# A change to a kernel

A Trainium2 kernel in raw Bass. Each change is traced through the code before it is run; then its result is given, and at the end why.

## The inputs

From the reference program:

~~~python
D_MODEL = 1024
BATCH = 1
SEQ = 128
DEPTH = 2
DEC_BATCH = 1
DEC_SEQ = 256
PAST_LEN = 128
GRID_W = 64
CHUNK = 128
EPS = 1e-6
A_GROUPS = 8
A_GROUP_DIM = 64
A_WIDTH = A_GROUPS * A_GROUP_DIM
B_HEADS = 8
B_QK_DIM = 64
B_V_DIM = 2 * B_QK_DIM
B_QK_WIDTH = B_HEADS * 2 * B_QK_DIM
B_WIDTH = B_HEADS * B_V_DIM
ROPE_THETA = 10000.0
ROPE_AXIS_DIM = B_QK_DIM // 2
ROPE_FREQS = ROPE_AXIS_DIM // 2
C_GROUPS = 4
C_GROUP_DIM = 128
C_WIDTH = C_GROUPS * C_GROUP_DIM
N_BRANCHES = 3
SPLIT_SIZES = (A_WIDTH, A_WIDTH, B_QK_WIDTH, B_QK_WIDTH, B_WIDTH, C_WIDTH, N_BRANCHES * D_MODEL)
IN_COLS = A_WIDTH * 2 + B_QK_WIDTH * 2 + B_WIDTH + C_WIDTH + N_BRANCHES * D_MODEL
N_EXPERTS = 16
N_EXPERT_GROUPS = 4
EXPERTS_PER_GROUP = N_EXPERTS // N_EXPERT_GROUPS
TOP_K = 2
D_EXPERT = 512
kernel_name = "hybrid_flow_prefix_diffattn_gmlp_fnet_moe"
_drawn_inputs = setup_inputs
def setup_inputs(seed: int = 0) -> dict:
    key = jax.random.key(seed)
    ks = iter(jax.random.split(key, 40))
    f32 = jnp.float32
    def nrm(shape, scale=1.0):
        return jax.random.normal(next(ks), shape, f32) * scale
    D = D_MODEL
    return {
        'x_prompt': nrm((BATCH, SEQ, D)),
        'x_sample': nrm((DEC_BATCH, DEC_SEQ, D)),
        'cache_k': nrm((DEC_BATCH, DEPTH, PAST_LEN, B_HEADS, 2 * B_QK_DIM)),
        'cache_v': nrm((DEC_BATCH, DEPTH, PAST_LEN, B_HEADS, B_V_DIM)),
        'c': nrm((DEC_BATCH, D)),
        'c_ctx': nrm((D,)),
        'w_mod': nrm((DEPTH, D, 6 * D), 0.1 * D ** -0.5),
        'b_mod': nrm((DEPTH, 6 * D), 0.02),
        'norm1_w': 1.0 + nrm((DEPTH, D), 0.02),
        'norm2_w': 1.0 + nrm((DEPTH, D), 0.02),
        'w_in': nrm((DEPTH, D, IN_COLS), D ** -0.5),
        'a_norm_w': 1.0 + nrm((DEPTH, A_WIDTH), 0.02),
        'a_w_s': nrm((DEPTH, A_GROUPS, CHUNK, CHUNK), CHUNK ** -0.5),
        'a_b_s': 1.0 + nrm((DEPTH, A_GROUPS, CHUNK), 0.1),
        'q_norm_w': 1.0 + nrm((DEPTH, B_QK_DIM), 0.02),
        'k_norm_w': 1.0 + nrm((DEPTH, B_QK_DIM), 0.02),
        'lambda_qk': nrm((DEPTH, 4, B_QK_DIM), 0.1),
        'subln_w': 1.0 + nrm((DEPTH, B_V_DIM), 0.02),
        'w_br_a': nrm((DEPTH, A_WIDTH, D), A_WIDTH ** -0.5),
        'w_br_b': nrm((DEPTH, B_WIDTH, D), B_WIDTH ** -0.5),
        'w_br_c': nrm((DEPTH, C_WIDTH, D), C_WIDTH ** -0.5),
        'w_out': nrm((DEPTH, D, D), D ** -0.5),
        'router_w': nrm((D, N_EXPERTS), D ** -0.5),
        'router_b': nrm((N_EXPERTS,), 0.01),
        'w_e_gate': nrm((DEPTH, N_EXPERTS, D, D_EXPERT), D ** -0.5),
        'w_e_up': nrm((DEPTH, N_EXPERTS, D, D_EXPERT), D ** -0.5),
        'w_e_down': nrm((DEPTH, N_EXPERTS, D_EXPERT, D), D_EXPERT ** -0.5),
    }
def setup_inputs(seed=0):
    import zlib
    import numpy as np
    out = dict(_drawn_inputs(seed))
    spreads = {}
    factors = {'cache_k': 3.346,
     'cache_v': 2.938,
     'norm1_w': 2.834,
     'norm2_w': 8.0,
     'a_norm_w': 8.0,
     'a_b_s': 8.0,
     'q_norm_w': 8.0,
     'k_norm_w': 2.8,
     'lambda_qk': 8.0,
     'subln_w': 8.0,
     'router_b': 6.254}
    for name, (base, spread) in spreads.items():
        noise = np.random.default_rng([zlib.crc32(name.encode()), seed]).standard_normal(out[name].shape)
        drawn = base * np.exp(spread * noise) if base else spread * noise
        out[name] = __import__('jax').numpy.asarray(drawn.astype(out[name].dtype))
    for name, factor in factors.items():
        out[name] = (out[name] * factor).astype(out[name].dtype)
    return out
~~~

## The kernel

This version passes the check below. Parts that the changes do not touch are left out, as marked.

~~~python
import math
import concourse.bass as bass
from concourse import mybir
F32 = mybir.dt.float32
F32R = mybir.dt.float32r
I32 = mybir.dt.int32
ACT = mybir.ActivationFunctionType
ALU = mybir.AluOpType
AX = mybir.AxisListType
P = 128
DEPTH = 2
D = 1024
NT = 3
T = NT * P
KD = D // P
W = 512
# ... lines 17 to 21 left out
NE = 16
EG = 4
RAW = 6
RING = 3
RING_MOE = 6
# ... lines 27 to 33 left out
W_IN_ORDER = [2, 3, 8, 4, 5, 1, 0, 6, 7]
BRANCHES = [("a", 0, 4), ("c", 2, 4), ("b", 1, 8)]
PAIRS_W_IN = 4 * len(W_IN_ORDER)
PAIRS_BR = sum(2 * (4 + s // 2) for _, _, s in BRANCHES)
# ... lines 38 to 44 stand in the diff
        USES.append(("gate", _g, _h, 4))
        USES.append(("br", _name, _h, _s // 2))
USES += [("gate", BRANCHES[2][1], h, 4) for h in range(2)]
USES += [("br", "b", h, 4) for h in range(2)]
# ... lines 49 to 53 left out
def lay_stream():
# ... lines 55 to 57 left out
    def add_pairs(names):
        for name in names:
            chunks.append(("pair", len(low)))
# ... lines 61 to 77 left out
CHUNKS, LOW, _DENSE, _MOE = lay_stream()
DENSE0, DENSE_CHUNK0 = [p for p, _ in _DENSE], [c for _, c in _DENSE]
MOE0, MOE_CHUNK0 = [p for p, _ in _MOE], [c for _, c in _MOE]
# ... lines 81 to 113 left out
R_MERGED = R_YB + HEADS
R_NORM2 = R_MERGED + KD
R_LOGITS = R_NORM2 + KD
R_BACK = R_LOGITS + 1
# ... lines 118 to 124 stand in the diff
    full_even=KD, full_odd=KD, hT_hi=2 * KD, hT_ready=2 * KD,
    aux_ready=AUX_ROUNDS, aux_free=AUX_ROUNDS,
    in_evac=N_IN, gate_evac=3 * 6, br_evac=3 * 6, out_evac=2,
    v_sumsq=1, v_meansq=1, v_root=1, vn_done=1, ya_tok=1, ya_hi=4, ya_ready=4,
# ... lines 129 to 137 left out
    pick_ready=NE, idx_acc=NE, idx_ready=NE, pickT_ready=NE, X_acc=NE + 1, xe_hi=NE + 1, xe_ready=NE + 1,
    gathered0=16 * NE // 2, gathered1=16 * NE // 2, silu_done=NE,
    a_done=NE, eT_acc=NE, eT_hi=NE, eT_ready=NE, out_hi=NE, out_ready=NE,
# ... lines 141 to 149 left out
def build(nc, io):
    sems = {}
    def sem(name):
        if name not in sems:
            sems[name] = nc.alloc_semaphore(name)
        return sems[name]
    def at(name, l, k):
        return l * PER[name] + CREDIT.get(name, 0) + k
    top = [(nc.sbuf_base + 63) // 64 * 64]
    def place(name, shape, dt, offset=None):
# ... lines 160 to 169 left out
    raw = place("raw", [P, RAW, 2, W], F32)
# ... lines 171 to 177 left out
    wxh = place("wxh", [P, RING_MOE, 2, W], F32R, wh_at)
    wxl = place("wxl", [P, RING_MOE, 2, W], F32R, wl_at)
# ... lines 180 to 222 left out
    xeT = place("xeT", [P, 2, 2, KD, P], F32R, r_ya + 8192)
    xeT1 = place("xeT1", [P, 2, KD, P], F32R, r_uv)
    eaT = place("eaT", [P, 2, 4, P], F32R, r_uv + 8192)
# ... lines 226 to 231 left out
    oes = [place("oe_even", [P, 2, D], F32R, r_ya), place("oe_odd", [P, 2, D], F32R, r_z)]
    oe = oes[0]
    sg = place("sg", [P, W], F32, r_kc)
    ae = place("ae", [P, W], F32, r_kc + 2048)
# ... lines 236 to 244 left out
    slot_gate = place("slot_gate", [P, 4], F32)
# ... lines 246 to 278 left out
    ps = nc.alloc_psum_tensor("ps", [P, 8, W], F32)
# ... lines 280 to 284 left out
    w_eg = io["w_e_gate"].rearrange("l e k n -> (l e k) n")
    w_eu = io["w_e_up"].rearrange("l e k n -> (l e k) n")
    w_ed = io["w_e_down"].rearrange("l e k n -> (l e k) n")
# ... lines 288 to 313 left out
    def is_expert(e, n):
        return isinstance(e, int) and e == n
    landed = [sem(f"chunk_landed{i}") for i in range(RAW)]
    def landed_at(c):
        return 16 * (c // RAW + 1)
    def released(c):
        kind, which = CHUNKS[c]
        return dict([LOW[which]]) if kind == "pair" else {"mod_used": MOD_COUNT[which]}
    def use_end(l, u):
        return DENSE0[l] + sum(use[3] for use in USES[:u + 1])
    CHUNKS_EXPERT = PAIRS_EXPERT
    def used_at(l, e, q):
        return e * PAIRS_EXPERT + (MOE0[l] + q + 1)
    def lo_at(l, e, q):
        if q < 0:
            q, e = q + PAIRS_EXPERT, e - 1
        name, value = LOW[MOE0[l] + q]
        per = sum(1 for i in range(PAIRS_EXPERT) if (i in POOL_Q) == (name == "lo_pool"))
        return name, e * per + value
    def expert_chunk(l, e, j):
        c = MOE_CHUNK0[l] + j
        return c % RAW, e * (16 * (CHUNKS_EXPERT // RAW)) + landed_at(c)
    def sync_program(sp):
        def split(l, e, j):
            name, value = lo_at(l, e, j)
            sp.wait_ge(sem(name), value)
# ... lines 340 to 349 left out
        def small_loads(l):
# ... lines 351 to 358 left out
            for dst, src in rows:
                sp.dma_start(dst, src).then_inc(sem("small_in"), 16)
            for dst, src in ((dft_lat, io["t_dft_lat"]), (dft_pr, io["t_dft_pr"]), (dft_ch, io["t_dft_ch"])):
                sp.dma_start(dst[tuple([slice(None)] * len(dst.shape))], src).then_inc(sem("dft_in"), 16)
        for n in MOD_FRONT:
            for half in range(2):
                if MOD_CHUNK[0, n, half] == RAW:
                    for t in range(NT):
                        src = io["x_prompt"][0, :, :] if t == 0 else io["x_sample"][0, (t - 1) * P:t * P, :]
                        sp.dma_start(x[:, t, :], src).then_inc(sem("x_in"), 16)
                load_mod(0, n, half)
        for l in range(DEPTH):
            p = DENSE0[l]
            for kind, which, half, pairs in USES:
                for k in range(pairs):
                    c = PAIR_CHUNK[p]
                    if kind == "in":
                        load(c, w_in, l * D + 2 * P * k, which * W)
                    elif kind == "gate":
                        load(c, w_in, l * D + 2 * P * k, IN_COLS - 3 * D + which * D + half * W)
                    elif kind == "br":
                        load(c, w_br[which], l * pairs * 2 * P + 2 * P * k, half * W)
                    else:
                        load(c, w_out, l * D + 2 * P * k, half * W)
                    p += 1
                    if p == DENSE0[l] + RAW:
                        if l == 0:
                            for dst, src in const_loads():
                                sp.dma_start(dst, src).then_inc(sem("const_in"), 16)
                        else:
                            sp.wait_ge(sem("x_ready"), at("x_ready", l, 0))
                        small_loads(l)
            for b in beside_router(l):
# ... lines 392 to 412 stand in the diff
                    sp.wait_ge(sem(f"over_dve{l}"), over_at("dve", e, b, OVER_DVE["pick"] if i == 0 else OVER_DVE[f"c{i - 1}"]))
                    src = (w_eg, w_eg, w_eu, w_eu, w_ed, w_ed)[i]
                    row = (l * NE + e) * (D if i < 4 else W) + (i % 2 * W if i < 4 else 0)
                    col = 0 if i < 4 else (i % 2) * W
                    sp.dma_start(raw[:, 0:2, :, :].rearrange("p c k n -> p (c k) n"), src[bass.ds(row, 4 * P), col:col + W].rearrange("(k p) n -> p k n", p=P)
                                 ).then_inc(sem(f"over_dma{l}"), 16)
            second_pass(sp, l, turn)
        for t in range(NT):
            sp.wait_ge(sem("x_ready"), at("x_ready", DEPTH - 1, t + 1))
            dst = io["y_prompt"][0, :, :] if t == 0 else io["y_sample"][0, (t - 1) * P:t * P, :]
            sp.dma_start(dst, x[:, t, :]).then_inc(sem("y_out"), 16)
        sp.wait_ge(sem("y_out"), 16 * NT)
    def tensor_program(pe):
        T3 = ((0, 0), (0, 1), (1, 0))
        def mm3(out, act_hl, w_hl, start, stop):
            for n, (i, j) in enumerate(T3):
                ins = pe.matmul(out, act_hl[i], w_hl[j], start=start and n == 0, stop=stop and n == 2)
            return ins
        def wait_pair(p):
            pe.wait_ge(sem(LOW[p][0]), LOW[p][1])
        def transpose(out, in_, **kw):
            n = in_.shape[0]
            return pe.transpose(out, in_, ident[0:n, 0:n])
# ... lines 436 to 438 left out
        def mod_part(l, n, half, bank):
            if in_own_buffer(l, n, half):
                slot, count = own_slot(l, n, half)
                pe.wait_ge(sem(f"own_landed{slot}"), 16 * count)
                w = own[slot]
            else:
                c = MOD_CHUNK[l, n, half]
                for i in range(2):
                    pe.wait_ge(landed[(c + i) % RAW], landed_at(c + i))
# ... lines 448 to 466 left out
        def gates_before(l, n, g):
            return 2 * GATE_BLOCKS.index((l, n)) + g
# ... lines 469 to 480 left out
        def block_gate(blocks, n, g, bank=2):
            i = [m for _, m in blocks].index(n)
            l = blocks[i][0]
            pe.wait_ge(sem("gate_done"), gates_before(l, n, g))
            spread_gate(l, n, i % 2, bank, g)
# ... lines 486 to 496 left out
        for l in range(DEPTH):
# ... lines 498 to 567 left out
                        last.then_inc(sem("pair_used"), 1)
# ... lines 569 to 584 left out
                    last.then_inc(sem("pair_used"), 1)
# ... lines 586 to 592 left out
                pe.sem_inc(sem("pair_used"), 2)
# ... lines 594 to 630 left out
                    pe.wait_ge(sem("gate_done"), gates_before(l, 4, 1))
                    spread_gate(l, 5, 1, 0, 1)
                elif p == 67:
                    pe.wait_ge(sem("gate_done"), gates_before(l, 5, 2))
# ... lines 635 to 778 left out
            blocks = beside_router(l)
            more = l + 1 < DEPTH
# ... lines 781 to 868 left out
            def token_sums(e, k, out):
                pe.wait_ge(sem("pick_ready"), at("pick_ready", l, 1) + e)
                for t in range(NT):
                    last = pe.matmul(out, pick[:, k % 2, t, :], tokens_r[:, t, :], start=t == 0, stop=t == NT - 1)
                last.then_inc(sem("idx_acc"), 1)
            def rows_landed(e, k):
                pe.wait_ge(sem(f"gathered{k % 2}"), (e - k % 2) * 8 + at(f"gathered{k % 2}", l, 16))
            def turn_rows(k, half, bank):
                for i in range(4):
                    last = transpose(ps[:, bank, i * P:(i + 1) * P], xg[:, k % 2, half * W + i * P:half * W + (i + 1) * P])
                return last
            def combine(count, c, parts):
                t, half = c // 2, c % 2
                if not (isinstance(count, int) and count < 2):
                    pe.wait_ge(sem("comb_done"), at("comb_done", l, -1) + count)
                for n, odd in enumerate(parts):
                    for s in range(2):
# ... lines 886 to 942 stand in the diff
            if more:
                part(11, 0)
                block_gate(blocks, 10, 1)
            pe.wait_ge(sem("slot_done"), at("slot_done", l, 1))
            rows_landed(0, 0)
            for half in range(2):
                turn_rows(0, half, 3 + half).then_inc(sem("X_acc"), 1)
            if more:
                part(11, 1)
                pe.wait_ge(sem("gate_done"), gates_before(l, 11, 0))
            else:
# ... lines 954 to 964 stand in the diff
                def wait_dve(k):
                    pe.wait_ge(over_dve, over_at("dve", e, b, k))
                def chunk(i):
                    wait_dve(OVER_DVE[f"c{i}"])
                    for k in range(4):
                        s = (xeT1 if i < 4 else eaT)
                        j = k + (4 * (i % 2) if i < 4 else 0)
                        last = mm3(ps[:, (2, 2, 3, 3, 4, 5)[i], :], (s[:, 0, j, :], s[:, 1, j, :]),
# ... lines 973 to 991 left out
                for c in range(6):
                    wait_dve(OVER_DVE["out_lo"] if c < 2 else OVER_DVE["part"] + c - 2)
# ... lines 994 to 998 left out
    def scalar_program(act):
        chain = Chain(act, "act_chain")
        link = chain.link
        def hi(p):
            c = PAIR_CHUNK[p]
            act.wait_ge(landed[c % RAW], landed_at(c))
            if p >= RING:
                act.wait_ge(sem("pair_used"), p - RING + 1)
            act.activation(wh[:, p % RING, :, :], raw[:, c % RAW, :, :], ACT.Copy
                           ).then_inc(sem("hi_done"), 1)
# ... lines 1009 to 1026 left out
        def gate_row(l, n, bank, g):
            act.wait_ge(sem("gate_acc"), 2 * GATE_BLOCKS.index((l, n)) + g + 1)
            act.activation(gbc[:, n // 10, g, (n % 2) * W:(n % 2 + 1) * W], ps[:, bank, :], ACT.Copy
                           ).then_inc(sem("gate_done"), 1)
# ... lines 1031 to 1047 left out
        for dst, src in first_loads():
# ... lines 1049 to 1057 left out
        for l in range(DEPTH):
# ... lines 1059 to 1098 left out
            def norm_full(which, r0, k):
# ... lines 1100 to 1103 left out
                for g, c in ((0, slice(0, P)), (1, slice(P, T))):
                    ins = act.activation(full[:, 1, c], ps[:, 6 + (r0 + k) % 2, c], ACT.Identity,
                                         scale=scl[:, which, k, g:g + 1], bias=shf[:, which, k, g:g + 1])
# ... lines 1107 to 1120 left out
            def evac(u):
                kind, which, half, _ = USES[u]
                act.wait_ge(sem("pair_used"), use_end(l, u))
                base = bank_of(u)
                src = ps[:, base:base + NT, :]
# ... lines 1126 to 1257 left out
            def exps(h, i):
                t = (1, 0, 2)[i]
                act.wait_ge(sem("score_max"), at("score_max", l, 3 * h + max(i, 1) + 1))
                for m in range(MAPS):
                    if t == 0:
                        out, src = e0[h % 2][:, m, :], ps[:, 4 + m, T:4 * P]
                    else:
                        out, src = e12[h % 2][:, t - 1, m, :], ps[:, (4 if t == 1 else 6) + m, 0:T]
# ... lines 1266 to 1288 left out
                    act.wait_ge(sem("pair_used"), use_end(l, AFTER - 1))
# ... lines 1290 to 1349 left out
            blocks = beside_router(l)
            more = l + 1 < DEPTH
# ... lines 1352 to 1366 left out
            act.activation(logT[:, :], ps[0:2 * NE, 4, 0:T], ACT.Copy).then_inc(sem("logit_copied"), 1)
# ... lines 1368 to 1377 left out
            for i in range(2 * NT):
# ... lines 1379 to 1383 left out
                if half:
                    act.wait_ge(sem("aux_free"), at("aux_free", l, r + 1))
                    act.dma_start(h2_rows[t * P:(t + 1) * P, 0:D], h2[:, t, :]).then_inc(sem("h2_out"), 16)
                if not more and i == 3:
                    gate_row(l, 10, 2, 1)
            act.wait_ge(sem("gate_ready"), at("gate_ready", l, 1))
            act.dma_start(h2_rows[:, D:ROW].rearrange("(t p) e -> p t e", p=P), gate[:, :, :]).then_inc(sem("h2_out"), 16)
            if more:
                block_row(blocks, 10)
                gate_row(l, 10, 2, 0)
            else:
                gate_row(l, 11, 2, 0)
                gate_row(l, 11, 2, 1)
            def expert_hi(e, q):
                place, value = expert_chunk(l, e, q)
                act.wait_ge(landed[place], value)
                if isinstance(e, int) and e == 0 and q < RING:
                    act.wait_ge(sem("pair_used"), MOE0[l] - (MOE0[l] - 1 - q) % RING)
                elif not (isinstance(e, int) and e == 0 and q < RING_MOE):
# ... lines 1403 to 1433 stand in the diff
            for half in range(2):
                act.wait_ge(sem("X_acc"), at("X_acc", l, 1 + half))
                act.activation(xeT[:, 0, 0, 4 * half:4 * half + 4, :], ps[:, 3 + half, :].rearrange("p (k n) -> p k n", k=4), ACT.Copy
                               ).then_inc(sem("xe_hi"), 1)
# ... lines 1438 to 1445 stand in the diff
                def wait_pe(k):
                    act.wait_ge(sem(f"over_pe{l}"), over_at("pe", e, b, k))
                def chunk(i):
                    act.wait_ge(sem(f"over_dma{l}"), over_at("dma", e, b, 16 * (i + 1)))
                    wait_pe(OVER_PE["gathered"] if i == 0 else OVER_PE[f"c{i - 1}"])
                    act.activation(wh[:, 0:2, :, :], raw[:, 0:2, :, :], ACT.Copy
                                   ).then_inc(over_act, 1)
                wait_pe(OVER_PE["gathered"])
                act.activation(xeT1[:, 0, :, :], ps[:, 0:2, :].rearrange("p b (k n) -> p (b k) n", k=4), ACT.Copy
# ... lines 1455 to 1458 left out
                act.activation(sg[:, :], ps[:, 2, :], ACT.Silu).then_inc(over_act, 1)
# ... lines 1460 to 1469 left out
    def gpsimd_program(pool):
        def low_parts(first, end):
            for p in range(first, end):
                if LOW[p][0] == "lo_pool":
                    pool.wait_ge(sem("hi_done"), p + 1)
                    pool.tensor_tensor(wl[:, p % RING, :, :], raw[:, PAIR_CHUNK[p] % RAW, :, :],
                                       wh[:, p % RING, :, :].bitcast(F32), ALU.subtract).then_inc(sem("lo_pool"), 1)
        pool.memset(cs[:, :, :], 0.0).then_inc(sem("cs_zero"), 1)
        for l in range(DEPTH):
            low_parts(DENSE0[l], MOE0[l])
            last_row = pool.to_reg(T - 1)
            def fetch_rows(e, k):
                pool.wait_ge(sem("idx_ready"), at("idx_ready", l, 1) + e)
# ... lines 1483 to 1500 stand in the diff
        dve.sem_inc(sem("x_ready"), 1)
        def columns(l, i):
            if i == 0:
                dve.wait_ge(sem("col_acc"), COL_BLOCKS.index((l, 3)) + 1)
                link(dve.tensor_copy(scol[:, :], ps[:, 5, 64:64 + 57]))
                dve.tensor_scalar(subc[:, :], scol[:, 24:25], laminit[:, l, 1:2], None, ALU.mult)
# ... lines 1507 to 1509 left out
            def by_group(first):
                return scol[:, first:first + KD].unsqueeze(2).to_broadcast([P, KD, 2])
            dve.tensor_tensor(shf[:, i, :, :], mc[:, 0, :, :], by_group(25 + 16 * i), ALU.add)
            link(dve.scalar_tensor_tensor(scl[:, i, :, :], mc[:, 1, :, :], 1.0, by_group(33 + 16 * i), ALU.add, ALU.add))
            dve.tensor_tensor(scl[:, i, :, :], scl[:, i, :, :], by_group(8 * i), ALU.mult).then_inc(sem("col_ready"), 1)
            dve.wait_ge(sem("col_ready"), at("col_ready", l, 1 + i))
        for l in range(DEPTH):
# ... lines 1517 to 1527 left out
            def tile_rows(n):
# ... lines 1529 to 1531 left out
                dve.tensor_scalar(xn[:, t, :], x[:, t, :], st[:, 9 + t:10 + t], None, ALU.mult).then_inc(sem("xn_done"), 1)
# ... lines 1533 to 1596 left out
            def turned(s):
# ... lines 1598 to 1601 left out
                for t in range(NT):
# ... lines 1603 to 1611 left out
                    else:
                        for j in range(2):
                            src = v.rearrange("p h (a j c) -> p h a j c", j=2, c=16)[:, :, :, 1 - j, :]
# ... lines 1615 to 1695 left out
                dve.wait_ge(sem("pair_used"), use_end(l, BR_USES[n]))
# ... lines 1697 to 1709 left out
            def maxima(h):
                for t in (1, 0, 2):
                    if t != 0:
                        dve.wait_ge(sem("score_acc"), at("score_acc", l, 2 * h + t))
                    if t == 0:
                        src = ps[:, 4:6, T:4 * P]
                    else:
                        b = 4 if t == 1 else 6
                        src = ps[:, b:b + 2, 0:T]
# ... lines 1719 to 1790 left out
            dve.wait_ge(sem("pair_used"), use_end(l, len(USES) - 2))
# ... lines 1792 to 1811 left out
            rank, pair, grank, wgt, den = rt[:, 4, 0:48], rt[:, 5, 0:12], rt[:, 5, 16:28], rt[:, 6, 0:48], rt[:, 7, 0:6]
# ... lines 1813 to 1832 left out
            dve.tensor_tensor(m48.rearrange("p (g i) -> p g i", i=EG), selv.rearrange("p (g i) -> p g i", i=EG),
                              grank.unsqueeze(2).to_broadcast([P, 12, EG]), ALU.mult).then_inc(sem("mask_done"), 1)
# ... lines 1835 to 1838 left out
            dve.tensor_tensor(gate[:, :, :], wgt.rearrange("p (t e) -> p t e", t=NT),
                              den[:, 3:6].unsqueeze(2).to_broadcast([P, NT, NE]), ALU.mult).then_inc(sem("gate_ready"), 1)
# ... lines 1841 to 1848 left out
            def expert_lo(e, q):
                if q % PAIRS_EXPERT in POOL_Q:
                    return
                dve.wait_ge(sem("hi_done"), used_at(l, e, q))
                dve.tensor_tensor(wxl[:, q % RING_MOE, :, :], raw[:, expert_chunk(l, 0, q)[0], :, :],
                                  wxh[:, q % RING_MOE, :, :].bitcast(F32), ALU.subtract).then_inc(sem("lo_dve"), 1)
            def make_pick(e, k):
                for t in range(NT):
                    ins = dve.tensor_scalar(pick[:, k % 2, t, :], iota[:, 0:P], slot[:, t, bass.ds(e, 1)], None, ALU.is_equal)
                ins.then_inc(sem("pick_ready"), 1)
            def slot_rows(e, k, out):
                dve.wait_ge(sem("idx_acc"), at("idx_acc", l, 1) + e)
                dve.tensor_scalar(slot_index[:, k % 4:k % 4 + 1], out, float(NO_TOKEN), None, ALU.add)
                dve.tensor_scalar(slot_token[:, k % 4:k % 4 + 1], out, float(NO_TOKEN), None, ALU.add).then_inc(sem("idx_ready"), 1)
            def turned_pick(e, k):
                dve.tensor_scalar(pickT[:, k % 2, :, :].rearrange("p t n -> p (t n)"), iota[:, :], slot_token[:, k:k + 1], None,
                                  ALU.is_equal).then_inc(sem("pickT_ready"), 1)
            def own_gate(e, k):
                dve.tensor_copy(slot_gate[:, k % 4:k % 4 + 1], xg[:, k % 2, bass.ds(e + D, 1)])
            def combine(count, c, write=False):
                t, half = c // 2, c % 2
                dst = y[:, t, half * W:(half + 1) * W]
                dve.wait_ge(sem("comb_acc"), at("comb_acc", l, 1) + count)
                if write:
# ... lines 1873 to 1922 stand in the diff
            make_pick(0, 0)
# ... lines 1924 to 1929 stand in the diff
            for half in range(2):
                dve.wait_ge(sem("xe_hi"), at("xe_hi", l, 1 + half))
                if half == 0:
                    own_gate(0, 0)
                s = slice(4 * half, 4 * half + 4)
# ... lines 1935 to 1943 stand in the diff
                def wait_act(k):
                    dve.wait_ge(sem(f"over_act{l}"), over_at("act", e, b, k))
                def wait_pe(k):
                    dve.wait_ge(sem(f"over_pe{l}"), over_at("pe", e, b, k))
                def chunk(i):
                    wait_act(OVER_ACT[f"c{i}"])
                    dve.tensor_tensor(wl[:, 0:2, :, :], raw[:, 0:2, :, :],
                                      wh[:, 0:2, :, :].bitcast(F32), ALU.subtract
                                      ).then_inc(over_dve, 1)
                dve.tensor_scalar(cnt[:, 2:5], slot[:, :, bass.ds(e, 1)].rearrange("p t a -> p (t a)"),
                                  float(-P * b), None, ALU.add).then_inc(sem(f"over_col{l}"), 1)
                dve.tensor_copy(cnt[:, 5:8], gate[:, :, bass.ds(e, 1)].rearrange("p t a -> p (t a)")
# ... lines 1956 to 1961 left out
                dve.tensor_tensor(xeT1[:, 1, :, :], ps[:, 0:2, :].rearrange("p b (k n) -> p (b k) n", k=4),
                                  xeT1[:, 0, :, :].bitcast(F32), ALU.subtract).then_inc(over_dve, 1)
# ... lines 1964 to 1969 left out
                dve.tensor_tensor(ae[:, :], ps[:, 3, :], sg[:, :], ALU.mult).then_inc(over_dve, 1)
                wait_act(OVER_ACT["a_hi"])
                dve.tensor_tensor(eaT[:, 1, :, :], ps[:, 7, :].rearrange("p (k n) -> p k n", k=4),
                                  eaT[:, 0, :, :].bitcast(F32), ALU.subtract).then_inc(over_dve, 1)
                chunk(4)
                chunk(5)
                wait_act(OVER_ACT["out_hi"])
# ... lines 1977 to 2057 left out
def kernel(**inputs):
# ... lines 2059 to 2066 left out
    for name, a in arrays.items():
        io[name] = nc.dram_tensor(name, a.shape, F32, kind="ExternalInput").ap()
    for name, shape in _OUTS:
        io[name] = nc.dram_tensor(name, shape, F32, kind="ExternalOutput").ap()
# ... lines 2071 to 2073 left out
~~~

## The check

Each version is built for the chip and then run in the instruction-level simulator with its race detector on. The run must end, and the outputs must be finite and agree with the reference within bounds. A version can fail by a data race, a semaphore race, a deadlock, NaN or inf, wrong values, a read of memory that it has not written, or a refusal by the build. The simulator fills memory that was never written with NaN and refuses most reads of bytes that still belong to an earlier tile.

## Change 1, to the kernel above

~~~diff
--- before.py
+++ after.py
@@ -38,7 +38,8 @@
 PAIRS_OUT = 8
 PAIRS_DENSE = PAIRS_W_IN + PAIRS_BR + PAIRS_OUT
 PAIRS_EXPERT = 12
-POOL_Q = (3, 9)
+POOL_Q = ()
+HEAD = 8
 USES = [("in", b, 0, 4) for b in W_IN_ORDER]
 for _name, _g, _s in BRANCHES[:2]:
     for _h in range(2):
@@ -118,7 +119,7 @@
 AUX_ROUNDS = R_BACK + 2 * NT
 ROW = D + NE
 NO_TOKEN = 2 * T
-COMBINED = 6 * (NE // 2 + 1)
+COMBINED = 6 * (NE // 2)
 PER = dict(
     col_ready=2,
     x_half=NT, sumhalf=NT, out_tile=NT, sumsq=2 * NT, meansq=2 * NT, root=2 * NT, xn_done=2 * NT,
@@ -392,21 +393,30 @@
                 for part in range(2):
                     if not in_own_buffer(*b, part):
                         load_mod(*b, part)
+            def load_pair(e, q, src, row, col):
+                place = expert_chunk(l, 0, q)[0]
+                sp.dma_start(raw[:, place, :, :],
+                             src[bass.ds(row, 2 * P), col:col + W].rearrange("(k p) n -> p k n", p=P)
+                             ).then_inc(landed[place], 16)
+            def load_up(e, i, q):
+                load_pair(e, q, (w_eg, w_eu)[i // 4], (l * NE + e) * D + i % 4 * 2 * P, 0)
+            def load_down(e, i, q):
+                load_pair(e, q, w_ed, (l * NE + e) * W + i % 2 * 2 * P, i // 2 * W)
+            for i in range(HEAD):
+                if i < RAW:
+                    for name, value in released(MOE_CHUNK0[l] + i - RAW).items():
+                        sp.wait_ge(sem(name), value)
+                else:
+                    split(l, 0, i - RAW)
+                load_up(0, i, i)
             def expert(e, k):
-                for j in range(CHUNKS_EXPERT):
-                    place = expert_chunk(l, 0, j)[0]
-                    if is_expert(e, 0) and j < RAW:
-                        for name, value in released(MOE_CHUNK0[l] + j - RAW).items():
-                            sp.wait_ge(sem(name), value)
+                last = is_expert(e, NE - 1)
+                for j in range(4 if last else PAIRS_EXPERT):
+                    split(l, e, HEAD + j - RAW)
+                    if last or j >= 8:
+                        load_down(e, j % 4 if last else j - 8, HEAD + j)
                     else:
-                        split(l, e, j - RAW)
-                    if j < 8:
-                        src, row, col = (w_eg, w_eu)[j // 4], (l * NE + e) * D + j % 4 * 2 * P, 0
-                    else:
-                        src, row, col = w_ed, (l * NE + e) * W + j % 2 * 2 * P, (j - 8) // 2 * W
-                    sp.dma_start(raw[:, place, :, :],
-                                 src[bass.ds(row, 2 * P), col:col + W].rearrange("(k p) n -> p k n", p=P)
-                                 ).then_inc(landed[place], 16)
+                        load_up(e + 1, j, HEAD + j)
             expert_loop(sp, expert)
             def turn(e, b):
                 for i in range(6):
@@ -886,57 +896,76 @@
                         last = pe.matmul(ps[:, 6 + c % 2, :], pickT[:, odd, t, :], oes[odd][:, s, half * W:(half + 1) * W],
                                          start=n == 0 and s == 0, stop=n == len(parts) - 1 and s == 1)
                 last.then_inc(sem("comb_acc"), 1)
+            def up_pair(e, q, k, i):
+                name, value = lo_at(l, e, q)
+                pe.wait_ge(sem(name), value)
+                for n in range(2):
+                    j = 2 * (i % 4) + n
+                    last = mm3(ps[:, 2 + i // 4, :], (xeT[:, k % 2, 0, j, :], xeT[:, k % 2, 1, j, :]),
+                               (wxh[:, q % RING_MOE, n, :], wxl[:, q % RING_MOE, n, :]), start=j == 0, stop=j == KD - 1)
+                last.then_inc(sem("pair_used"), 1)
+            def down_pair(e, q, i):
+                name, value = lo_at(l, e, q)
+                pe.wait_ge(sem(name), value)
+                for n in range(2):
+                    j = 2 * (i % 2) + n
+                    last = mm3(ps[:, 4 + i // 2, :], (eaT[:, 0, j, :], eaT[:, 1, j, :]),
+                               (wxh[:, q % RING_MOE, n, :], wxl[:, q % RING_MOE, n, :]), start=j == 0, stop=j == 3)
+                last.then_inc(sem("pair_used"), 1)
+            def turn_act(count):
+                pe.wait_ge(sem("a_done"), at("a_done", l, 1) + count)
+                for j in range(4):
+                    last = transpose(ps[:, 0, j * P:(j + 1) * P], ae[:, j * P:(j + 1) * P])
+                last.then_inc(sem("eT_acc"), 1)
+            def head():
+                for i in range(HEAD):
+                    if i < 4 and i % 2 == 0:
+                        pe.wait_ge(sem("xe_ready"), at("xe_ready", l, 1 + i // 2))
+                    up_pair(0, i, 0, i)
+                    if i == 1:
+                        token_sums(2, 2, ps[:, 0, 0:2])
+                    if more and i in (2, 4):
+                        block_gate(blocks, 11, i // 4, 7)
+                    if i == 5:
+                        pe.wait_ge(sem("idx_ready"), at("idx_ready", l, 3))
+                        rows_landed(1, 1)
+                        turn_rows(1, 0, 0)
+                        turn_rows(1, 1, 1).then_inc(sem("X_acc"), 1)
+                pe.wait_ge(sem("gate_done"), gates_before(l, 11, 2))
             def expert(e, k):
-                first, last_one = is_expert(e, 0), is_expert(e, NE - 1)
-                ends = isinstance(e, int) and e >= NE - 2
-                start = isinstance(e, int) and e < 2
-                if not first:
-                    pe.wait_ge(sem("xe_ready"), at("xe_ready", l, 2) + e)
-                for q in range(8):
-                    if first and q < 4 and q % 2 == 0:
-                        pe.wait_ge(sem("xe_ready"), at("xe_ready", l, 1 + q // 2))
-                    name, value = lo_at(l, e, q)
-                    pe.wait_ge(sem(name), value)
-                    for i in range(2):
-                        j = 2 * (q % 4) + i
-                        last = mm3(ps[:, 2 + q // 4, :], (xeT[:, k % 2, 0, j, :], xeT[:, k % 2, 1, j, :]),
-                                   (wxh[:, q % RING_MOE, i, :], wxl[:, q % RING_MOE, i, :]), start=j == 0, stop=j == KD - 1)
-                    last.then_inc(sem("pair_used"), 1)
-                    if first and more and q in (2, 4):
-                        block_gate(blocks, 11, q // 4, 7)
-                    if q == (3 if first else 1) and not ends:
-                        token_sums(e + 2, k, ps[:, 0, 0:2])
-                    if q >= 2 and k % 2 == 0 and not start:
-                        if q == 2:
-                            pe.wait_ge(sem("out_ready"), at("out_ready", l, 0) + e)
-                            pe.wait_ge(sem("pickT_ready"), at("pickT_ready", l, 0) + e)
-                        combine(e * 3 + (q - 2 - 6), q - 2, (0, 1))
-                    if q >= 2 and last_one:
-                        if q == 2:
-                            pe.wait_ge(sem("out_ready"), at("out_ready", l, NE - 1))
-                            pe.wait_ge(sem("pickT_ready"), at("pickT_ready", l, NE - 1))
-                        combine(3 * NE - 6 + q - 2, q - 2, (0,))
-                    if q == 6 and first:
-                        pe.wait_ge(sem("gate_done"), gates_before(l, 11, 2))
-                    if q == 6 and not last_one:
-                        if not ends:
-                            pe.wait_ge(sem("idx_ready"), at("idx_ready", l, 3) + e)
-                        rows_landed(e + 1, k + 1)
-                        turn_rows(k + 1, 0, 0)
-                        turn_rows(k + 1, 1, 1).then_inc(sem("X_acc"), 1)
-                pe.wait_ge(sem("a_done"), at("a_done", l, 1) + e)
-                for j in range(4):
-                    last = transpose(ps[:, 4, j * P:(j + 1) * P], ae[:, j * P:(j + 1) * P])
-                last.then_inc(sem("eT_acc"), 1)
+                last = is_expert(e, NE - 1)
+                pairs = k % 2 == 0 and not is_expert(e, 0)
+                late = isinstance(e, int)
+                if not last:
+                    pe.wait_ge(sem("xe_ready"), at("xe_ready", l, 3) + e)
+                    pe.wait_ge(sem("silu_done"), at("silu_done", l, 1) + e)
+                    for i in range(8):
+                        up_pair(e, HEAD + i, k + 1, i)
+                        if i == 0:
+                            turn_act(e)
+                        if i == 1 and not (late and e + 3 >= NE):
+                            token_sums(e + 3, k + 3, ps[:, 1, 0:2])
+                        if i == 5 and not (late and e + 2 >= NE):
+                            pe.wait_ge(sem("eT_ready"), at("eT_ready", l, 1) + e)
+                            if not (late and e + 3 >= NE):
+                                pe.wait_ge(sem("idx_ready"), at("idx_ready", l, 4) + e)
+                            rows_landed(e + 2, k + 2)
+                            turn_rows(k + 2, 0, 0)
+                            turn_rows(k + 2, 1, 1).then_inc(sem("X_acc"), 1)
+                        if i >= 3 and pairs:
+                            if i == 3:
+                                pe.wait_ge(sem("out_ready"), at("out_ready", l, 0) + e)
+                                pe.wait_ge(sem("pickT_ready"), at("pickT_ready", l, 0) + e)
+                            combine(e * 3 + (i - 3 - 6), i - 3, (0, 1))
                 pe.wait_ge(sem("eT_ready"), at("eT_ready", l, 1) + e)
-                for q in range(8, PAIRS_EXPERT):
-                    name, value = lo_at(l, e, q)
-                    pe.wait_ge(sem(name), value)
-                    for i in range(2):
-                        j = 2 * (q % 2) + i
-                        last = mm3(ps[:, 4 + (q - 8) // 2, :], (eaT[:, 0, j, :], eaT[:, 1, j, :]),
-                                   (wxh[:, q % RING_MOE, i, :], wxl[:, q % RING_MOE, i, :]), start=j == 0, stop=j == 3)
-                    last.then_inc(sem("pair_used"), 1)
+                if not is_expert(e, 0):
+                    pe.wait_ge(sem("out_ready"), at("out_ready", l, 0) + e)
+                for i in range(4):
+                    down_pair(e, HEAD + i + (0 if last else 8), i)
+                    if i == 0 and pairs and not last:
+                        combine(e * 3 + (5 - 6), 5, (0, 1))
+                    if i == 1 and is_expert(e, NE - 2):
+                        turn_act(NE - 1)
             pe.wait_ge(sem("aux_free"), at("aux_free", l, AUX_ROUNDS))
             token_sums(0, 0, ps[:, 6, 0:2])
             token_sums(1, 1, ps[:, 7, 0:2])
@@ -954,11 +983,12 @@
                 pe.wait_ge(sem("gate_done"), gates_before(l, 11, 2))
             if l + 1 < DEPTH:
                 pe.wait_ge(sem("col_ready"), at("col_ready", l + 1, 1))
+            head()
             expert_loop(pe, expert)
             pe.wait_ge(sem("out_ready"), at("out_ready", l, NE))
             pe.wait_ge(sem("pickT_ready"), at("pickT_ready", l, NE))
             for c in range(6):
-                combine(3 * NE + c, c, (1,))
+                combine(3 * NE - 6 + c, c, (0, 1))
             def turn(e, b):
                 over_dve = sem(f"over_dve{l}")
                 over_pe = sem(f"over_pe{l}")
@@ -1403,31 +1433,42 @@
                     act.wait_ge(sem("pair_used"), used_at(l, e, q - RING_MOE))
                 act.activation(wxh[:, q % RING_MOE, :, :], raw[:, place, :, :], ACT.Copy
                                ).then_inc(sem("hi_done"), 1)
+            def gate_part(count, pair):
+                act.wait_ge(sem("pair_used"), pair)
+                act.activation(sg[:, :], ps[:, 2, :], ACT.Silu).then_inc(sem("silu_done"), 1)
+            def rows_hi(count, k):
+                act.wait_ge(sem("X_acc"), count)
+                act.activation(xeT[:, k % 2, 0, :, :], ps[:, 0:2, :].rearrange("p b (k n) -> p (b k) n", n=P), ACT.Copy
+                               ).then_inc(sem("xe_hi"), 1)
+            def act_hi(count):
+                act.wait_ge(sem("eT_acc"), at("eT_acc", l, 1) + count)
+                act.activation(eaT[:, 0, :, :], ps[:, 0, :].rearrange("p (k n) -> p k n", k=4), ACT.Copy
+                               ).then_inc(sem("eT_hi"), 1)
+            def out_hi(k, pair):
+                act.wait_ge(sem("pair_used"), pair)
+                act.activation(oes[k % 2][:, 0, :].rearrange("p (b n) -> p b n", b=2), ps[:, 4:6, :], ACT.Identity,
+                               scale=slot_gate[:, k % 4:k % 4 + 1]).then_inc(sem("out_hi"), 1)
             def expert(e, k):
-                first, last_one = is_expert(e, 0), is_expert(e, NE - 1)
-                for q in range(4, 9):
+                late = isinstance(e, int)
+                if not is_expert(e, 0):
+                    out_hi(k + 3, used_at(l, e, HEAD - 1))
+                if is_expert(e, NE - 1):
+                    out_hi(k, used_at(l, e, HEAD + 3))
+                    return
+                expert_hi(e, 14)
+                act_hi(e)
+                for q in (15, 16, 17):
                     expert_hi(e, q)
-                    if first and more and q in (5, 6):
-                        gate_row(l, 11, 7, q - 5)
-                act.wait_ge(sem("pair_used"), used_at(l, e, 3))
-                act.activation(sg[:, :], ps[:, 2, :], ACT.Silu).then_inc(sem("silu_done"), 1)
-                expert_hi(e, 9)
-                if not last_one:
-                    act.wait_ge(sem("X_acc"), at("X_acc", l, 3) + e)
-                    act.activation(xeT[:, (k + 1) % 2, 0, :, :], ps[:, 0:2, :].rearrange("p b (k n) -> p (b k) n", n=P), ACT.Copy
-                                   ).then_inc(sem("xe_hi"), 1)
-                for q in range(10, 12 if last_one else 13):
+                gate_part(e, used_at(l, e, HEAD + 3))
+                expert_hi(e, 18)
+                expert_hi(e, 19)
+                if not (late and e + 2 >= NE):
+                    rows_hi(at("X_acc", l, 4) + e, k + 2)
+                for q in range(20, 24 if is_expert(e, NE - 2) else 26):
                     expert_hi(e, q)
-                act.wait_ge(sem("eT_acc"), at("eT_acc", l, 1) + e)
-                act.activation(eaT[:, 0, :, :], ps[:, 4, :].rearrange("p (k n) -> p k n", k=4), ACT.Copy
-                               ).then_inc(sem("eT_hi"), 1)
-                if not last_one:
-                    for q in range(13, 16):
-                        expert_hi(e, q)
-                act.wait_ge(sem("xe_ready"), at("xe_ready", l, 2) + e)
-                act.wait_ge(sem("pair_used"), used_at(l, e, PAIRS_EXPERT - 1))
-                act.activation(oes[k % 2][:, 0, :].rearrange("p (b n) -> p b n", b=2), ps[:, 4:6, :], ACT.Identity,
-                               scale=slot_gate[:, k:k + 1]).then_inc(sem("out_hi"), 1)
+                if is_expert(e, NE - 2):
+                    act.wait_ge(sem("pair_used"), used_at(l, NE - 2, HEAD + 11))
+                    act_hi(NE - 1)
             expert_hi(0, 0)
             if more:
                 gate_row(l, 10, 2, 1)
@@ -1438,8 +1479,15 @@
             expert_hi(0, 1)
             if more:
                 block_row(blocks, 11)
-            expert_hi(0, 2)
-            expert_hi(0, 3)
+            for q in range(2, 9):
+                expert_hi(0, q)
+                if more and q in (5, 6):
+                    gate_row(l, 11, 7, q - 5)
+            gate_part(0, used_at(l, 0, 3))
+            expert_hi(0, 9)
+            rows_hi(at("X_acc", l, 3), 1)
+            for q in range(10, 14):
+                expert_hi(0, q)
             expert_loop(act, expert)
             def turn(e, b):
                 over_act = sem(f"over_act{l}")
@@ -1483,18 +1531,9 @@
                 pool.indirect_dma_start(xg[:, k % 2, :], None, h2_rows[:, :],
                                         bass.IndirectOffsetOnAxis(ap=slot_index[:, k % 4:k % 4 + 1], axis=0),
                                         bounds_check=last_row, oob_is_err=False).then_inc(sem(f"gathered{k % 2}"), 16)
-            def expert(e, k):
-                for q in POOL_Q:
-                    pool.wait_ge(sem("hi_done"), used_at(l, e, q))
-                    pool.tensor_tensor(wxl[:, q % RING_MOE, :, :], raw[:, expert_chunk(l, 0, q)[0], :, :],
-                                       wxh[:, q % RING_MOE, :, :].bitcast(F32), ALU.subtract).then_inc(sem("lo_pool"), 1)
-                    if q == POOL_Q[0] and e < NE - 2:
-                        fetch_rows(e + 2, k + 2)
             pool.wait_ge(sem("h2_out"), at("h2_out", l, 16 * (NT + 1)))
-            fetch_rows(0, 0)
-            fetch_rows(1, 1)
             for e in range(NE):
-                expert(e, e % 4)
+                fetch_rows(e, e)
     def vector_program(dve):
         chain = Chain(dve, "dve_chain")
         link = chain.link
@@ -1873,50 +1912,65 @@
                     dve.tensor_copy(dst, ps[:, 6 + c % 2, :]).then_inc(sem("comb_done"), 1)
                 else:
                     dve.tensor_tensor(dst, ps[:, 6 + c % 2, :], dst, ALU.add).then_inc(sem("comb_done"), 1)
+            def rows_lo(e, k, count):
+                dve.wait_ge(sem("xe_hi"), count)
+                own_gate(e, k)
+                dve.tensor_tensor(xeT[:, k % 2, 1, :, :], ps[:, 0:2, :].rearrange("p b (k n) -> p (b k) n", n=P),
+                                  xeT[:, k % 2, 0, :, :].bitcast(F32), ALU.subtract).then_inc(sem("xe_ready"), 1)
+            def gated(count, pair):
+                dve.wait_ge(sem("silu_done"), at("silu_done", l, 1) + count)
+                dve.wait_ge(sem("pair_used"), pair)
+                dve.tensor_tensor(ae[:, :], ps[:, 3, :], sg[:, :], ALU.mult).then_inc(sem("a_done"), 1)
+            def act_lo(count):
+                dve.wait_ge(sem("eT_hi"), at("eT_hi", l, 1) + count)
+                dve.tensor_tensor(eaT[:, 1, :, :], ps[:, 0, :].rearrange("p (k n) -> p k n", k=4),
+                                  eaT[:, 0, :, :].bitcast(F32), ALU.subtract).then_inc(sem("eT_ready"), 1)
+            def out_lo(count, k):
+                dve.wait_ge(sem("out_hi"), at("out_hi", l, 1) + count)
+                dve.scalar_tensor_tensor(oes[k % 2][:, 1, :].rearrange("p (b n) -> p b n", b=2), ps[:, 4:6, :],
+                                         slot_gate[:, k % 4:k % 4 + 1],
+                                         oes[k % 2][:, 0, :].bitcast(F32).rearrange("p (b n) -> p b n", b=2),
+                                         ALU.mult, ALU.subtract).then_inc(sem("out_ready"), 1)
             def expert(e, k):
-                first, last_one = is_expert(e, 0), is_expert(e, NE - 1)
-                ends = isinstance(e, int) and e >= NE - 2
-                start = isinstance(e, int) and e < 2
-                if not ends:
-                    make_pick(e + 2, k)
-                expert_lo(e, 3)
-                expert_lo(e, 4)
-                if not ends:
-                    slot_rows(e + 2, k + 2, ps[:, 0, 0:1])
+                late = isinstance(e, int)
+                more_picks = not (late and e + 3 >= NE)
+                if not is_expert(e, 0):
+                    out_lo(e - 1, k + 3)
+                if is_expert(e, NE - 1):
+                    turned_pick(e, k)
+                    out_lo(e, k)
+                    return
                 if is_expert(e, 2):
                     dve.wait_ge(sem("gate_acc"), 2 * (GATE_BLOCKS.index((l, 11)) + 1))
                     if l + 1 < DEPTH:
                         dve.wait_ge(sem("col_acc"), COL_BLOCKS.index((l + 1, 3)) + 1)
                 def added(c):
-                    if k % 2 == 0 and not start:
+                    if k % 2 == 0 and not is_expert(e, 0):
                         combine(e * 3 + (c - 6), c, write=is_expert(e, 2))
-                    elif last_one:
-                        combine(3 * NE - 6 + c, c)
-                for c in range(5):
-                    expert_lo(e, 5 + c)
+                if more_picks:
+                    make_pick(e + 3, k + 3)
+                expert_lo(e, 14)
+                act_lo(e)
+                expert_lo(e, 15)
+                if more_picks:
+                    slot_rows(e + 3, k + 3, ps[:, 1, 0:1])
+                expert_lo(e, 16)
+                for c in range(3):
+                    expert_lo(e, 17 + c)
                     added(c)
-                dve.wait_ge(sem("silu_done"), at("silu_done", l, 1) + e)
-                dve.wait_ge(sem("pair_used"), used_at(l, e, 7))
-                dve.tensor_tensor(ae[:, :], ps[:, 3, :], sg[:, :], ALU.mult).then_inc(sem("a_done"), 1)
+                if not (late and e + 2 >= NE):
+                    rows_lo(e + 2, k + 2, at("xe_hi", l, 4) + e)
+                added(3)
+                expert_lo(e, 20)
+                added(4)
+                gated(e + 1, used_at(l, e, HEAD + 7))
+                expert_lo(e, 21)
                 added(5)
-                if not last_one:
-                    dve.wait_ge(sem("xe_hi"), at("xe_hi", l, 3) + e)
-                    own_gate(e + 1, k + 1)
-                    dve.tensor_tensor(xeT[:, (k + 1) % 2, 1, :, :], ps[:, 0:2, :].rearrange("p b (k n) -> p (b k) n", n=P),
-                                      xeT[:, (k + 1) % 2, 0, :, :].bitcast(F32), ALU.subtract).then_inc(sem("xe_ready"), 1)
-                expert_lo(e, 10)
-                dve.wait_ge(sem("eT_hi"), at("eT_hi", l, 1) + e)
-                dve.tensor_tensor(eaT[:, 1, :, :], ps[:, 4, :].rearrange("p (k n) -> p k n", k=4),
-                                  eaT[:, 0, :, :].bitcast(F32), ALU.subtract).then_inc(sem("eT_ready"), 1)
-                expert_lo(e, 11)
                 turned_pick(e, k)
-                if not last_one:
-                    for q in range(12, 15):
-                        expert_lo(e, q)
-                dve.wait_ge(sem("out_hi"), at("out_hi", l, 1) + e)
-                dve.scalar_tensor_tensor(oes[k % 2][:, 1, :].rearrange("p (b n) -> p b n", b=2), ps[:, 4:6, :], slot_gate[:, k:k + 1],
-                                         oes[k % 2][:, 0, :].bitcast(F32).rearrange("p (b n) -> p b n", b=2),
-                                         ALU.mult, ALU.subtract).then_inc(sem("out_ready"), 1)
+                for q in range(22, 24 if is_expert(e, NE - 2) else 26):
+                    expert_lo(e, q)
+                if is_expert(e, NE - 2):
+                    act_lo(NE - 1)
             dve.wait_ge(sem("flag_ready"), at("flag_ready", l, 1))
             dve.wait_ge(sem("slot_done"), at("slot_done", l, 1))
             dve.wait_ge(sem("iota_in"), 16 * (l + 1))
@@ -1924,6 +1978,7 @@
             make_pick(1, 1)
             slot_rows(0, 0, ps[:, 6, 0:1])
             slot_rows(1, 1, ps[:, 7, 0:1])
+            make_pick(2, 2)
             if l + 1 < DEPTH:
                 columns(l + 1, 0)
             expert_lo(0, 0)
@@ -1935,9 +1990,18 @@
                 dve.tensor_tensor(xeT[:, 0, 1, s, :], ps[:, 3 + half, :].rearrange("p (k n) -> p k n", k=4),
                                   xeT[:, 0, 0, s, :].bitcast(F32), ALU.subtract).then_inc(sem("xe_ready"), 1)
                 expert_lo(0, 1 + half)
+            expert_lo(0, 3)
+            expert_lo(0, 4)
+            slot_rows(2, 2, ps[:, 0, 0:1])
+            for q in range(5, 9):
+                expert_lo(0, q)
+            rows_lo(1, 1, at("xe_hi", l, 3))
+            gated(0, used_at(l, 0, 7))
+            for q in range(9, 14):
+                expert_lo(0, q)
             expert_loop(dve, expert)
             for c in range(6):
-                combine(3 * NE + c, c)
+                combine(3 * NE - 6 + c, c)
             dve.wait_ge(sem("comb_done"), at("comb_done", l, COMBINED))
             def turn(e, b):
                 over_dve = sem(f"over_dve{l}")
~~~

### Trace

1. Hunks in order.
 - Constants: `POOL_Q = ()`, `HEAD = 8`, `COMBINED = 6 * (NE // 2)` = 48.
 - Sync: the first 8 gate/up pairs load up front, then per expert 8 up pairs of e+1 and 4 down pairs of e.
 - PE: new `head`, `up_pair`, `down_pair`, `turn_act`. Banks in `expert`: 0 (eT and turned rows), 1 (token sums and turned rows), 2/3 up, 4/5 down, 6/7 combine.
 - PE tail: `combine(3 * NE - 6 + c, c, (0, 1))`.
 - ACT: `gate_part`, `rows_hi`, `act_hi`, `out_hi`, with hi running to q = 25.
 - Pool: gathers only.
 - DVE: `rows_lo`, `gated`, `act_lo`, `out_lo`, with picks three experts ahead.

2. Do the stream totals agree? Loads: 8 + 15*12 + 4 = 192. `pair_used` follows the same sum. Hi: q 0..13 = 14, experts 0..13 give 168, expert 14 gives q 14..23 = 10, so 192. Lo runs the same ranges. 192 = 16*12, matching `used_at`. A boundary: (e,25) is followed by (e+1,14) = (e,26), so there is no gap.

3. Do q values from 12 up break `lo_at`? It reads `LOW[MOE0[l] + q]` with q up to 19, where the old code stayed below 12. `used_at` counts absolute pairs, and `use_end` starts layer 1 from `DENSE0[1]`, so the stream has to number all 192 expert pairs of layer 0. That points to entries present for q up to 19. The body of `lay_stream` is left out. With `POOL_Q` empty, `per` is 12 for `lo_dve`, consistent with e*12. The places q%6 repeat every 12.

4. Do the per-layer counts match `PER`?
 - `X_acc`: 2 + 1 + 14 (e = 0..13) = 17; `xe_hi` and `xe_ready` likewise.
 - `silu_done` and `a_done`: 1 + 15 = 16.
 - `eT_acc`, `eT_hi`, `eT_ready`: 15 + 1 = 16.
 - `pick_ready`, `idx_acc`, `idx_ready`: 3 + 13 = 16.
 - `out_hi`, `out_ready`: 15 + 1 = 16; `pickT_ready` 16.
 - combine: e = 2,4..14 gives 7*6 = 42, plus 6 at the end = 48 = `COMBINED`.
 The counts agree.

5. Can banks 0 and 1 collide in a middle trip? PE in expert e first waits `xe_ready` at(3)+e, so rows e+1 have been read out of banks 0 and 1. `turn_act(e)` writes bank 0 and `token_sums(e+3)` writes bank 1. At i = 5 PE waits `eT_ready` (bank 0 read by ACT, then DVE) and `idx_ready` at(4)+e (bank 1 read by `slot_rows`), then turns rows e+2. For e = 13 no token sums exist, and both their wait and their write are skipped. The Trainium skill makes simultaneous access by two engines to one bank and quadrant an error; these waits separate them.

6. Banks 2 to 5. Bank 2 is rewritten by up(e+1) after `silu_done` at(1)+e. Bank 3 is first written at i = 4, after `turn_act(e)` waited `a_done`. Banks 4/5 are rewritten only after `out_ready` at(0)+e. For e = 0, bank 4 was released by `xe_ready` 2, and bank 5's `columns` read precedes that on DVE.

7. SBUF reuse.
 - `ae`: `gated(e+1)` follows `act_lo(e)`, whose wait descends from `eT_acc`.
 - `sg`: `gate_part(e+1)` follows `act_hi(e)`, descending from `a_done` of e.
 - `eaT`: `act_hi(e)` follows `out_hi` waiting the last down pair of e-1; for expert 15 ACT waits `used_at(l, NE - 2, HEAD + 11)` explicitly.
 - `oes[0]` of e-3, for odd e, is read last by combine 5, issued after down pair 0 of expert e-1; `out_hi` waits down pair 3. The Trainium skill says matmuls complete in program order.

8. Is `slot_gate` ordered now that ACT's `xe_ready` wait is gone from the output step? `out_hi` waits for a down pair of e-1; PE waited `xe_ready` for those rows before that expert's up pairs, and `own_gate` precedes that increment on DVE. The order holds transitively. The ring of four slots puts e+2 over e-2, whose `out_lo` is an expert earlier.

9. Gathers: `fetch_rows(e+3)` overwrites the `xg` slot of e+1. Its `idx_ready` comes from `slot_rows(e+3)` in expert e, after `rows_lo(e+1)`, which followed the PE turn and contains `own_gate`. First trip: `slot_rows(2)` follows both `xe_hi` waits. `pick` slot (k+1)%2 was consumed by e+1's `idx_acc`, already waited. `pickT` of an even expert is rewritten after `added(5)`; an odd expert's slot was consumed one expert before.

10. Do the queues block each other? Expert 2: hi 14 needs pair 8 (PE i = 0). `act_hi` needs `turn_act` after i = 0. Hi 15..17 need i = 1..3. Combine 2 at i = 5 needs `added(0)`, after lo 17. Hi 18/19 need i = 4/5; `rows_hi` needs the turn at i = 5, issued before combine 2. `added(3)` and `added(4)` match i = 6 and 7. Lo 21 needs pair 15; `added(5)` needs combine 5 after down pair 0, whose lo 16 is done. Lo 25 needs pair 19. In expert 14, `turn_act(15)` sits after down pair 1 and its `a_done` came earlier. No cycle appears. In the prologue, `rows_hi(…, 1)` needs PE i = 5, which needs `slot_rows(2, 2)` after lo 4, reached earlier.

11. First `token_sums(2, 2, ps[:, 0, 0:2])` moves from q = 3 to i = 1, ahead of the first `block_gate(blocks, 11, ...)` and of the second `xe_ready` wait. Could bank 0 still have a reader, such as ACT's `block_row(blocks, 11)`, which stands after `expert_hi(0, 1)`? The bank that `part(11, …)` writes is in left-out lines, so no conflict can be established. The pick itself is written by `make_pick(2, 2)` after `slot_rows(0, 0)` freed slot 0.

12. Does dynamic e spoil the `late` tests? Those need experts 13 to 15 as integers. `expert_loop` is left out; k-indexed four-slot rings and `is_expert(e, 2)` fit static groups of four at both ends.

13. Weighing: counts close, the bank waits close, and the queue walk has no cycle. The riskiest printed access is turning rows e+2 into banks 0/1 mid-expert, closed by `pe.wait_ge(sem("eT_ready"), at("eT_ready", l, 1) + e)` and the `idx_ready` wait beside it. The remaining doubt is step 11's early bank 0 write in layer 0, which would be a data race. The forecast is a pass.

Verdict before the run: it passes the check (chance of passing: 70 in 100).

### Result

The version passed the check. It also gave the right result on a Trainium2 chip.

## Why change 1 passed

A near version failed with a data race:

~~~text
RaceCondition: Single-core race (core 0)
WRITE(eaT_104) without proper synchronization with prior op READ(eaT_104) which is PE instruction #3665, but this WRITE is only synchronized with PE instructions through #3663.
Prior Instruction I-6141 :  PE Matmult out=[dt.float32@ps_set+2560:[[4096, 128], [1, 512]]] in=[dt.float32r@wxl_56_set:[[6144, 128], [1, 512]], dt.float32r@eaT_104_set:[[1024, 128], [1, 128]]] start_tensor_calc=False stop_tensor_calc=False tile_size=(128, 128) tile_position=(0, 0) 
[cut]
~~~

From that version to this one:

~~~diff
--- before.py
+++ after.py
@@ -1468,4 +1468,5 @@
                     expert_hi(e, q)
                 if is_expert(e, NE - 2):
+                    act.wait_ge(sem("pair_used"), used_at(l, NE - 2, HEAD + 11))
                     act_hi(NE - 1)
             expert_hi(0, 0)
~~~

The tightest place is the end of expert 14. `if i == 1 and is_expert(e, NE - 2): turn_act(NE - 1)` puts expert 15's transposes between expert 14's down pairs 1 and 2. Their `eT_acc` therefore rises while down pairs 2 and 3 still have `eaT` to read, and `act_hi(NE - 1)` writes `eaT[:, 0]`. For experts 1 to 14 `act_hi(e)` stands after `out_hi`, whose `pair_used` value is the last down pair of e-1; expert 0 has no earlier expert in its layer. For expert 15 that `out_hi` comes after `act_hi(NE - 1)`, so it protects nothing.

The line that closes it is `act.wait_ge(sem("pair_used"), used_at(l, NE - 2, HEAD + 11))`. HEAD + 11 = 19 is q = 16 + 3, down pair 3 of expert 14. DVE's `act_lo(NE - 1)` is held behind it through `eT_hi`.

The near version lacks only this wait. Its message names a PE read of `eaT_104` into `ps_set+2560`; 2560 / 512 is bank 5, which down pairs 2 and 3 write. The unshifted `eaT_104` with `wxl` is the j = 0 product, so likely down pair 2. The write was ordered only through #3663, likely the transposes' `eT_acc`, against reader #3665. That here the write into the reused buffer must be synchronized with PE's earlier reads of it comes from the message.

The trace in hindsight. Step 7 decided it: it named the explicit `used_at(l, NE - 2, HEAD + 11)` wait as what guards `eaT` for expert 15, and the near version's race confirms that this wait is needed. Step 13 ranked the turning of rows into banks 0 and 1 as riskiest; the near run shows the `eaT` reuse to be a place that does break. Step 3 rested on the left-out `lay_stream`, step 12 on the left-out `expert_loop`, and step 11 left open bank 0's earlier reader in left-out lines. The simulator pass settles these three doubts for the build and the race detector, and the reported chip run gave the right result.

To carry over. When software pipelining moves the next stage's transposes in among the current stage's matmuls, check that the write into the shared operand buffer waits for the last matmul reading it, especially in the peeled last trip where the usual ordering wait comes later.
